# Expert-phase weight buffering: a second extra split slot in place of two extra raw slots

A Trainium2 kernel in raw Bass, reviewed for correctness before it was run.

## The reference

~~~python
import jax, jax.numpy as jnp
from jax import lax
import numpy as np
D_MODEL = 1024
BATCH = 1
SEQ = 256
DEPTH = 2
HEAD_DIM = 64
SB_HEADS = (3 * D_MODEL) // (8 * HEAD_DIM)
FOX_HEADS = (3 * D_MODEL) // (8 * HEAD_DIM)
SB_DIM = SB_HEADS * HEAD_DIM
FOX_DIM = FOX_HEADS * HEAD_DIM
POOL_WINDOWS = (2, 4, 8, 16)
POOL_DIM = D_MODEL // 4
POOL_GROUP = POOL_DIM // len(POOL_WINDOWS)
MIX_DIM = SB_DIM + FOX_DIM + POOL_DIM
SPLIT_POINTS = [SB_DIM, 2 * SB_DIM, 3 * SB_DIM,
                3 * SB_DIM + FOX_DIM, 3 * SB_DIM + 2 * FOX_DIM, 3 * SB_DIM + 3 * FOX_DIM,
                3 * SB_DIM + 3 * FOX_DIM + FOX_HEADS]
C_IN = 3 * SB_DIM + 3 * FOX_DIM + FOX_HEADS + POOL_DIM
Q_BLOCK = 128
MEM_LEN = 256
XA_HEADS = 4
XA_HEAD_DIM = D_MODEL // XA_HEADS
D_FF = ((8 * D_MODEL // 3 + 255) // 256) * 256
N_EXPERTS = 8
TOP_K = 2
MOE_BLOCK = 256
N_DENSE = (DEPTH + 1) // 2
N_MOE = DEPTH // 2
EPS = 1e-6
kernel_name = 'hymba_sb_fox_pool_moe_trunk'
def rmsnorm(x, g):
    xf = x.astype(jnp.float32)
    y = xf * lax.rsqrt(jnp.mean(xf * xf, axis=-1, keepdims=True) + EPS)
    return (y * g.astype(jnp.float32)).astype(x.dtype)
def _heads(t, n):
    b, s, _ = t.shape
    return t.reshape(b, s, n, HEAD_DIM).transpose(0, 2, 1, 3)
def _merge_blocks(o):
    nb, b, h, q, dh = o.shape
    return o.transpose(1, 0, 3, 2, 4).reshape(b, nb * q, h * dh)
def stick_breaking_attention(q, k, v):
    _, _, s_len, dh = q.shape
    scale = dh ** -0.5
    s_idx = jnp.arange(s_len)
    def block(i):
        t0 = i * Q_BLOCK
        qb = lax.dynamic_slice_in_dim(q, t0, Q_BLOCK, axis=2)
        z = jnp.einsum('bhqd,bhsd->bhqs', qb, k).astype(jnp.float32) * scale
        t_idx = t0 + jnp.arange(Q_BLOCK)
        mask = s_idx[None, :] < t_idx[:, None]
        log_beta = jax.nn.log_sigmoid(z)
        log_keep = jnp.where(mask, log_beta - z, 0.0)
        later = lax.cumsum(log_keep, axis=3, reverse=True) - log_keep
        w = jnp.where(mask, jnp.exp(log_beta + later), 0.0)
        return jnp.einsum('bhqs,bhsd->bhqd', w.astype(v.dtype), v)
    return _merge_blocks(lax.map(block, jnp.arange(s_len // Q_BLOCK)))
def forgetting_attention(q, k, v, log_f_cum):
    _, _, s_len, dh = q.shape
    scale = dh ** -0.5
    s_idx = jnp.arange(s_len)
    def block(i):
        t0 = i * Q_BLOCK
        qb = lax.dynamic_slice_in_dim(q, t0, Q_BLOCK, axis=2)
        cq = lax.dynamic_slice_in_dim(log_f_cum, t0, Q_BLOCK, axis=2)
        logits = (jnp.einsum('bhqd,bhsd->bhqs', qb, k).astype(jnp.float32) * scale
                  + cq[..., :, None] - log_f_cum[..., None, :])
        t_idx = t0 + jnp.arange(Q_BLOCK)
        mask = s_idx[None, :] <= t_idx[:, None]
        p = jax.nn.softmax(jnp.where(mask, logits, -jnp.inf), axis=-1)
        return jnp.einsum('bhqs,bhsd->bhqd', p.astype(v.dtype), v)
    return _merge_blocks(lax.map(block, jnp.arange(s_len // Q_BLOCK)))
def multiscale_pool(u, pool_w, pool_scale):
    _, s_len, _ = u.shape
    pos = jnp.arange(s_len)
    outs = []
    for g, win in enumerate(POOL_WINDOWS):
        ug = u[..., g * POOL_GROUP:(g + 1) * POOL_GROUP].astype(jnp.float32)
        cs = jnp.cumsum(ug, axis=1)
        cs_prev = jnp.pad(cs, ((0, 0), (win, 0), (0, 0)))[:, :s_len]
        count = jnp.minimum(pos + 1, win).astype(jnp.float32)[None, :, None]
        r = ((cs - cs_prev) / count - ug).astype(u.dtype)
        outs.append(r @ pool_w[g])
    return jnp.concatenate(outs, axis=-1) * pool_scale
def hybrid_mixer(hn, w_in, b_forget, pool_w, pool_scale, w_out):
    proj = hn @ w_in
    sq, sk, sv, fq, fk, fv, f_logit, u = jnp.split(proj, SPLIT_POINTS, axis=-1)
    sb = stick_breaking_attention(_heads(sq, SB_HEADS), _heads(sk, SB_HEADS), _heads(sv, SB_HEADS))
    log_f = jax.nn.log_sigmoid((f_logit + b_forget).astype(jnp.float32))
    log_f_cum = jnp.cumsum(log_f, axis=1).transpose(0, 2, 1)
    fox = forgetting_attention(_heads(fq, FOX_HEADS), _heads(fk, FOX_HEADS), _heads(fv, FOX_HEADS), log_f_cum)
    pool = multiscale_pool(u, pool_w, pool_scale)
    return jnp.concatenate([sb, fox, pool], axis=-1) @ w_out
def memory_cross_attention(hn, mn, wq, wkv, wo):
    b, s_len, _ = hn.shape
    m_len = mn.shape[1]
    q = (hn @ wq).reshape(b, s_len, XA_HEADS, XA_HEAD_DIM)
    k, v = jnp.split(mn @ wkv, 2, axis=-1)
    k = k.reshape(b, m_len, XA_HEADS, XA_HEAD_DIM)
    v = v.reshape(b, m_len, XA_HEADS, XA_HEAD_DIM)
    logits = jnp.einsum('bqhd,bmhd->bhqm', q, k).astype(jnp.float32) * (XA_HEAD_DIM ** -0.5)
    p = jax.nn.softmax(logits, axis=-1)
    o = jnp.einsum('bhqm,bmhd->bqhd', p.astype(v.dtype), v).reshape(b, s_len, D_MODEL)
    return o @ wo
def swiglu(h, w_gate, w_up, w_down):
    return (jax.nn.silu(h @ w_gate) * (h @ w_up)) @ w_down
def moe_swiglu(h, router_w, w_gate, w_up, w_down):
    b, s_len, d = h.shape
    xf = h.reshape(-1, d)
    n_tok = xf.shape[0]
    n_pairs = n_tok * TOP_K
    logits = (xf @ router_w).astype(jnp.float32)
    top_val, top_idx = lax.top_k(logits, TOP_K)
    gates = jax.nn.softmax(top_val, axis=-1)
    e_flat = top_idx.reshape(-1)
    tok_flat = jnp.repeat(jnp.arange(n_tok), TOP_K)
    g_flat = gates.reshape(-1)
    order = jnp.argsort(e_flat)
    e_s, tok_s, g_s = e_flat[order], tok_flat[order], g_flat[order]
    counts = jnp.bincount(e_flat, length=N_EXPERTS)
    padded = ((counts + MOE_BLOCK - 1) // MOE_BLOCK) * MOE_BLOCK
    start = jnp.cumsum(counts) - counts
    pend = jnp.cumsum(padded)
    pstart = pend - padded
    dest = pstart[e_s] + (jnp.arange(n_pairs) - start[e_s])
    n_blocks = -(-n_pairs // MOE_BLOCK) + N_EXPERTS
    n_rows = n_blocks * MOE_BLOCK
    buf_tok = jnp.zeros((n_rows,), jnp.int32).at[dest].set(tok_s.astype(jnp.int32))
    buf_g = jnp.zeros((n_rows,), jnp.float32).at[dest].set(g_s)
    blk_e = jnp.clip(jnp.searchsorted(pend, jnp.arange(n_blocks) * MOE_BLOCK, side='right'), 0, N_EXPERTS - 1)
    xs = xf[buf_tok].reshape(n_blocks, MOE_BLOCK, d)
    def expert_block(args):
        xb, e = args
        return swiglu(xb, w_gate[e], w_up[e], w_down[e])
    ys = lax.map(expert_block, (xs, blk_e)).reshape(n_rows, d)
    ys = ys * buf_g[:, None].astype(ys.dtype)
    out = jnp.zeros((n_tok, d), h.dtype).at[buf_tok].add(ys)
    return out.reshape(b, s_len, d)
def setup_inputs(seed: int = 0) -> dict:
    key = jax.random.key(seed)
    ks = jax.random.split(key, 26)
    f32 = jnp.float32
    def nrm(k, shape, fan_in):
        return jax.random.normal(k, shape, f32) * (fan_in ** -0.5)
    def gain(k, shape):
        return 1.0 + 0.05 * jax.random.normal(k, shape, f32)
    return {
        'x': jax.random.normal(ks[0], (BATCH, SEQ, D_MODEL), f32),
        'mem': jax.random.normal(ks[1], (BATCH, MEM_LEN, D_MODEL), f32),
        'mix_norm_pre': gain(ks[2], (DEPTH, D_MODEL)),
        'mix_norm_post': gain(ks[3], (DEPTH, D_MODEL)),
        'w_in': nrm(ks[4], (DEPTH, D_MODEL, C_IN), D_MODEL),
        'b_forget': 2.0 + 0.5 * jax.random.normal(ks[5], (DEPTH, FOX_HEADS), f32),
        'pool_w': nrm(ks[6], (DEPTH, len(POOL_WINDOWS), POOL_GROUP, POOL_GROUP), POOL_GROUP),
        'pool_scale': 1.0 + 0.1 * jax.random.normal(ks[7], (DEPTH, POOL_DIM), f32),
        'w_out': nrm(ks[8], (DEPTH, MIX_DIM, D_MODEL), MIX_DIM),
        'xa_norm_pre': gain(ks[9], (DEPTH, D_MODEL)),
        'xa_norm_post': gain(ks[10], (DEPTH, D_MODEL)),
        'mem_norm': gain(ks[11], (DEPTH, D_MODEL)),
        'xa_wq': nrm(ks[12], (DEPTH, D_MODEL, D_MODEL), D_MODEL),
        'xa_wkv': nrm(ks[13], (DEPTH, D_MODEL, 2 * D_MODEL), D_MODEL),
        'xa_wo': nrm(ks[14], (DEPTH, D_MODEL, D_MODEL), D_MODEL),
        'ffn_norm_pre': gain(ks[15], (DEPTH, D_MODEL)),
        'ffn_norm_post': gain(ks[16], (DEPTH, D_MODEL)),
        'dense_w_gate': nrm(ks[17], (N_DENSE, D_MODEL, D_FF), D_MODEL),
        'dense_w_up': nrm(ks[18], (N_DENSE, D_MODEL, D_FF), D_MODEL),
        'dense_w_down': nrm(ks[19], (N_DENSE, D_FF, D_MODEL), D_FF),
        'router_w': nrm(ks[20], (N_MOE, D_MODEL, N_EXPERTS), D_MODEL),
        'moe_w_gate': nrm(ks[21], (N_MOE, N_EXPERTS, D_MODEL, D_FF), D_MODEL),
        'moe_w_up': nrm(ks[22], (N_MOE, N_EXPERTS, D_MODEL, D_FF), D_MODEL),
        'moe_w_down': nrm(ks[23], (N_MOE, N_EXPERTS, D_FF, D_MODEL), D_FF),
    }
def reference(x, mem, mix_norm_pre, mix_norm_post, w_in, b_forget, pool_w, pool_scale, w_out,
              xa_norm_pre, xa_norm_post, mem_norm, xa_wq, xa_wkv, xa_wo,
              ffn_norm_pre, ffn_norm_post, dense_w_gate, dense_w_up, dense_w_down,
              router_w, moe_w_gate, moe_w_up, moe_w_down):
    h = x
    for i in range(DEPTH):
        a = hybrid_mixer(rmsnorm(h, mix_norm_pre[i]), w_in[i], b_forget[i], pool_w[i], pool_scale[i], w_out[i])
        h = h + rmsnorm(a, mix_norm_post[i])
        c = memory_cross_attention(rmsnorm(h, xa_norm_pre[i]), rmsnorm(mem, mem_norm[i]),
                                   xa_wq[i], xa_wkv[i], xa_wo[i])
        h = h + rmsnorm(c, xa_norm_post[i])
        hn = rmsnorm(h, ffn_norm_pre[i])
        j = i // 2
        if i % 2 == 0:
            f = swiglu(hn, dense_w_gate[j], dense_w_up[j], dense_w_down[j])
        else:
            f = moe_swiglu(hn, router_w[j], moe_w_gate[j], moe_w_up[j], moe_w_down[j])
        h = h + rmsnorm(f, ffn_norm_post[i])
    return h
_drawn_inputs = setup_inputs
def setup_inputs(seed=0):
    import zlib
    import numpy as np
    out = dict(_drawn_inputs(seed))
    spreads = {}
    factors = {}
    for name, (base, spread) in spreads.items():
        noise = np.random.default_rng([zlib.crc32(name.encode()), seed]).standard_normal(out[name].shape)
        drawn = base * np.exp(spread * noise) if base else spread * noise
        out[name] = __import__('jax').numpy.asarray(drawn.astype(out[name].dtype))
    for name, factor in factors.items():
        out[name] = (out[name] * factor).astype(out[name].dtype)
    return out
~~~

## The kernel before

This version passed the check below.

Parts that the change does not touch are left out, as marked.

~~~python
from contextlib import ExitStack, nullcontext
import numpy as np
import concourse.bass as bass
from concourse import mybir
ALU = mybir.AluOpType
ACT = mybir.ActivationFunctionType
AX_X = mybir.AxisListType.X
F32 = mybir.dt.float32
F32R = mybir.dt.float32r
I32 = mybir.dt.int32
U32 = mybir.dt.uint32
P = 128
D = 1024
SEQ = 256
DEPTH = 2
KT = D // P
TT = SEQ // P
HD = 64
HEADS = 6
MIX = HEADS * HD
PAIRS = HEADS // 2
XH = 4
XHD = D // XH
FF = 2816
FFC = 256
STEPS = FF // FFC
FPS = FFC // P
EXPERTS = 8
WINDOWS = (2, 4, 8, 16)
PAD = WINDOWS[-1]
SMALL_DMAS = 2 + DEPTH * len(WINDOWS)
HALF = 512
BANKS = 8
LOW = -1.0e30
TRI = P + SEQ
RAW = 6
MORE = 2
SPLIT = 3
AHEAD = SPLIT + 1
PIECE = KT * FFC
PIECE_DMAS = 1
NORMS = 7
PIECES = 30
MIXER = 3 * STEPS
HALF_BLOCK = P // 2
WIDE = 2 * FFC
WIDE_STEPS = 6
GROUPS = 4
STRAIGHT = {0: 3, 5: 3}
WIDE_SLOTS = {3: P + P // 4, 4: SEQ}
MOST = {1: HALF_BLOCK, 2: P, **WIDE_SLOTS}
TAKEN = 2 * FF // P
FILLED = TAKEN - 2 * WIDE_STEPS
STAGES = [("mixT", 4), ("u", 2), ("f", 1), ("fqk", 6), ("sqk", 6), ("pool", 2), ("v", 6), ("out", 8),
          ("memT", 4), ("xk", 8), ("xv", 8), ("xaT", 4), ("xq", 8), ("xo", 8), ("ffT", 4)]
COUNT = dict(STAGES)
TURNED_BEFORE = {("out", 6): "memT", ("xv", 2): "xaT"}
ORDER = [(name, i) for name, count in STAGES if name not in TURNED_BEFORE.values() for i in range(count)]
for _before, _name in TURNED_BEFORE.items():
    _at = ORDER.index(_before)
    ORDER[_at:_at] = [(_name, i) for i in range(COUNT[_name])]
SPLIT_STAGES = ("mixT", "pool", "memT", "xaT", "ffT")
MIXED_IN_ORDER = [k for k in range(KT) if k % PAIRS < PAIRS - 1 or k >= 2 * PAIRS] + [PAIRS - 1, 2 * PAIRS - 1]
PIECE_STAGES = ("u", "fqk", "sqk", "v", "out", "xk", "xv", "xq", "xo")
PIECE_TILES = [(name, i) for name in PIECE_STAGES for i in range(0, COUNT[name], 2)]
assert len(PIECE_TILES) == PIECES
PER_LAYER = len(ORDER)
NORMED = ("out", "xo")
def splits(layer, name):
    return name in SPLIT_STAGES and (layer, name) != (DEPTH - 1, "ffT")
def movers():
    who = [0]
    for layer in range(DEPTH):
        who += [1 if splits(layer, name) or name in NORMED else (i + 1) % 2 for name, i in ORDER]
    return who
MOVER = movers()
C_IDENT, C_EPS, C_FIRST = 0, 128, 132
C_IOTA, C_TWICE, C_FOLD, C_KEPT = 132, 388, 516, 644
C_TRI, C_NEG, C_ONES = 644, 772, 900
C_STRICT, C_MIN, C_CAUSAL = 1156, 1540, 1924
C_INV, C_END = 2308, 2820
G_MIX, G_XA, G_MEM, G_FF, G_POOL, G_ROWS = 0, 16, 32, 48, 64, 68
GAIN_OF = {"mixT": G_MIX, "xaT": G_XA, "memT": G_MEM, "ffT": G_FF}
C_MOE = (DEPTH - 1) * (PIECES + MIXER) + PIECES
TOTAL = C_MOE + MIXER * EXPERTS
# ... lines 86 to 93 left out
def lay_out(given):
    pieces = np.zeros((TOTAL, P, PIECE), np.float32)
    def put(c, block):
        pieces[c].reshape(P, -1, block.shape[1])[:] = block.reshape(-1, P, block.shape[1]).transpose(1, 0, 2)
    fox, pool = 3 * MIX, 6 * MIX + HEADS
    for layer in range(DEPTH):
        w_in, w_kv = given["w_in"][layer], given["xa_wkv"][layer]
        of_stage = {"u": w_in[:, pool:], "fqk": w_in[:, fox:fox + 2 * MIX], "sqk": w_in[:, 0:2 * MIX],
                    "out": given["w_out"][layer], "xk": w_kv[:, 0:D], "xv": w_kv[:, D:],
                    "xq": given["xa_wq"][layer], "xo": given["xa_wo"][layer]}
        sb, forgetting = w_in[:, 2 * MIX:3 * MIX], w_in[:, 5 * MIX:6 * MIX]
        of_stage["v"] = np.concatenate([sb, forgetting], axis=1)
        for p, (stage, i) in enumerate(PIECE_TILES):
            put(layer * (PIECES + MIXER) + p, of_stage[stage][:, i // 2 * FFC:(i // 2 + 1) * FFC])
# ... lines 108 to 143 left out
        c[64 * (g % 2):64 * (g % 2) + 64, col:col + SEQ] = 1.0 / np.minimum(np.arange(SEQ) + 1, w)
    c[:, C_EPS] = 1e-6
    c[:, C_TWICE:C_TWICE + P] = i == 2 * (j % HALF_BLOCK)
    c[:, C_FOLD:C_FOLD + P] = (i == j + 1) & (j % 2 == 0)
    return c
def build(nc, a, out, consts_dram):
    with ExitStack() as ctx:
        def sb(name, shape, dt=F32):
            return ctx.enter_context(nc.sbuf_tensor(name, shape, dt))
        def sem(name):
            return ctx.enter_context(nc.semaphore(name))
        banks = ctx.enter_context(nc.psum_tensor("banks", [P, BANKS, HALF], F32))
        raw = sb("raw", [P, RAW, PIECE])
        w_high = sb("w_high", [P, SPLIT, PIECE], F32R)
        w_low = sb("w_low", [P, SPLIT, PIECE], F32R)
        rows = sb("rows", [P, 2, 2 * KT * SEQ], F32R)
        res = sb("res", [P, TT, D])
        cst = sb("cst", [P, C_KEPT])
        eT = sb("eT", [P, GROUPS, SEQ], F32R)
        hT_high, hT_low = eT[:, 0:FPS, :], eT[:, FPS:2 * FPS, :]
        f_high, f_low = (eT[:, i, 0:KT * HEADS].rearrange("p (k h) -> p k h", k=KT) for i in range(2))
        gcols = sb("gcols", [P, G_ROWS])
        stats = sb("stats", [P, 3, 2 * NORMS * DEPTH])
        small = sb("small", [P, 328])
        count_i = sb("count_i", [P, EXPERTS], I32)
        topi = sb("topi", [P, TT, 8], U32)
        with ExitStack() as before_experts:
            xn = before_experts.enter_context(nc.sbuf_tensor("xn", [P, TT, D], F32))
            phase = before_experts.enter_context(nc.sbuf_tensor("phase", [P, 9 * D], F32))
            early = before_experts.enter_context(nc.sbuf_tensor("early", [P, C_END - C_KEPT], F32))
            poolw = before_experts.enter_context(nc.sbuf_tensor("poolw", [P, DEPTH, 2, P], F32))
            w_forget = before_experts.enter_context(nc.sbuf_tensor("w_forget", [P, DEPTH, KT, HEADS], F32))
            h_res = before_experts.enter_context(nc.sbuf_tensor("h_res", [P, TT, D], F32))
        xn_low = sb("xn_low", [P, TT, D], F32R)
        xn_high = sb("xn_high", [P, TT, D], F32R)
        place = sb("place", [P, TT, SEQ], F32R)
        eT_low = sb("eT_low", [P, GROUPS, SEQ], F32R)
        after_heads = sb("after_heads", [P, 4096])
        fold = sb("fold", [P, P], F32R)
        high_more = sb("high_more", [P, PIECE], F32R)
        low_more = sb("low_more", [P, PIECE], F32R)
        raw_more = sb("raw_more", [P, MORE, PIECE])
        kept = nc.dram_tensor("kept", (SEQ, D), F32, kind="Internal").ap()
        ident = cst[:, C_IDENT:C_IDENT + P]
        neg_tri = early[:, C_TRI - C_KEPT:C_TRI + P - C_KEPT]
        neg_ones = early[:, C_NEG - C_KEPT:C_NEG + P - C_KEPT]
        ones = early[:, C_ONES - C_KEPT:C_ONES + SEQ - C_KEPT]
        strict = early[:, C_STRICT - C_KEPT:C_STRICT + TRI - C_KEPT]
        low_min = early[:, C_MIN - C_KEPT:C_MIN + TRI - C_KEPT]
        causal = early[:, C_CAUSAL - C_KEPT:C_CAUSAL + TRI - C_KEPT]
        iota = cst[:, C_IOTA:C_IOTA + SEQ]
        inv_count = early[:, C_INV - C_KEPT:C_INV + 2 * SEQ - C_KEPT].rearrange("p (c t) -> p c t", c=2)
        twice = cst[:, C_TWICE:C_TWICE + P]
        fold_plain = cst[:, C_FOLD:C_FOLD + P]
        eps = cst[:, C_EPS:C_EPS + 1]
        def low_rows(half, columns):
            return (eT, eT_low)[half][:, 0:columns // P, P:2 * P]
        def in_blocks(t):
            return t.rearrange("p (g n) -> p g n", n=P)
        def view(t, at, *dims):
            n = int(np.prod(dims))
            flat = t[:, at:at + n]
            if len(dims) == 1:
                return flat
            if len(dims) == 2:
                return flat.rearrange("p (a b) -> p a b", a=dims[0])
            return flat.rearrange("p (a b c) -> p a b c", a=dims[0], b=dims[1])
        def plain(t):
            return t.bitcast(F32)
        (x_high, x_low), (mix_high, mix_low) = (
            [view(rows[:, i, :], j * KT * SEQ, KT, SEQ) for j in range(2)] for i in range(2))
        x_high_f, x_low_f = plain(x_high), plain(x_low)
        qkT = view(phase, 0, 12, SEQ)
        vals = view(phase, 3072, TT, 2 * MIX)
        fox_p = view(phase, 4608, 2, TRI)
        fox_pT = view(phase, 5376, 2, TRI)
        sb_l = view(phase, 6144, 2, TRI)
        sb_keep = view(phase, 6912, 2, TRI)
        sb_w = view(phase, 7680, 2, TRI)
        forget = view(phase, 8448, 3, SEQ)
        mem_n = view(phase, 0, TT, D)
# ... lines 225 to 282 left out
        gpost_in = sem("gpost_in")
        raw_in = [sem(f"raw_in{s}") for s in range(RAW + MORE)]
        h_kept, h_back = sem("h_kept"), sem("h_back")
        high_ready = sem("high_ready")
# ... lines 287 to 349 left out
        def wait_used(eng, layer, c, r):
            start = first_piece(layer)
            p = c - start - SPLIT
            if p < 0:
                if layer:
# ... lines 355 to 359 left out
            if p >= PIECES or not isinstance(r, int) or r:
                eng.wait_ge(mixed, r * RAW + (c - SPLIT - before_mixer(layer) + 1))
        def weights(at, *dims):
            return view(w_high[:, at, :], 0, *dims), view(w_low[:, at, :], 0, *dims)
        def parts_before(layer, stage):
            return (2 * COUNT["out"] + 2 * TT) * layer + (*NORMED, "y").index(stage) * COUNT["out"]
# ... lines 366 to 379 left out
        def plain_tile(move, layer, stage, i):
# ... lines 381 to 401 left out
            return move(dst[:, i % 2, cols], src)
        c_moe = C_MOE
        def width(s):
            return of_step(s) * FFC
        def wait_mixed(eng, c):
            eng.wait_ge(mixed, MIXER + (c - c_moe + 1))
        def step_at(e, s):
            return STEPS + WIDE_STEPS * e + s
# ... lines 410 to 445 left out
                            return
                        rest = "_".join(str(groups) for groups in classes[1:])
                        eng.br_cond(tokens < MOST[classes[0]] + 1, f"{name}_class{classes[0]}_{e}", f"{name}_of{rest}_{e}")
                    choose(f"of{rest}", classes[1:])
                if here > 1:
                    choose(f"under{here}", list(range(1, here)))
                choose(f"over{here}", list(range(here + 1, GROUPS + 1)))
                for groups in range(1, GROUPS + 1):
                    if groups != here:
                        with nc.body(f"{name}_class{groups}_{e}", parent=before, valid_engines=[eng.engine]):
                            back = eng.mark_branch_hint_location()
                            back = do(e, groups) or back
                            eng.br(f"{name}_next{e}").branch_hint(back)
            nc.switch_bb(f"{name}_done")
        def blocks_of(s):
            return width(s) // P
        def bank_wide(half, s, j):
            return 4 + j + (half * blocks_of(s) if s == WIDE_STEPS - 1 else 0)
        def taken_at(e, half, s, j):
            return TAKEN * e + 2 * WIDE // P * s + half * blocks_of(s) + j + 1
        def filled_at(e, half, s, j):
            return FILLED * e + 2 * (WIDE // P - 1) * s + half * (blocks_of(s) - 1) + j + 1
        sums_up = view(after_heads, D, WIDE // P, SEQ)
        silu_wide = view(after_heads, 2048, WIDE // P, SEQ)
        def own_rows(h):
            return slice(HD * (h % 2), HD * (h % 2) + HD)
        def decay_rows(h, at):
            first_row = HD - HD * (h % 2) + at
            return slice(first_row, first_row + HEADS)
        def head_bank(layer, b):
            return banks[:, (tile(layer, "pool") + b) % BANKS, :]
        def cross_bank(layer, b):
            return banks[:, (tile(layer, "xq") + b) % BANKS, :]
        def halves_of_output(dst, blocks):
            if blocks == 1:
                return [(dst[:, 0, j * HALF:(j + 1) * HALF], banks[:, j, :]) for j in range(2)]
            return [(dst[:, j, :], banks[:, 2 * j:2 * j + 2, :].rearrange("p a b -> p (a b)")) for j in range(2)]
        more_split = c_moe + SPLIT
        def split_slot(c):
            return c % SPLIT if c < more_split else (SPLIT, *((more_split + i) % SPLIT for i in range(SPLIT)))[(c - more_split) % AHEAD]
        def high_at(c):
            return w_high[:, split_slot(c), :] if split_slot(c) < SPLIT else high_more[:, :]
        def low_at(c):
            return w_low[:, split_slot(c), :] if split_slot(c) < SPLIT else low_more[:, :]
        def weights_of(c, *dims):
            return view(high_at(c), 0, *dims), view(low_at(c), 0, *dims)
        more_from = c_moe + RAW
        ring = list(range(RAW, RAW + MORE)) + [(more_from + i) % RAW for i in range(RAW)]
        def slot(c):
            return c % RAW if c < more_from else ring[(c - more_from) % len(ring)]
        def raw_at(c):
            return raw[:, slot(c), :] if slot(c) < RAW else raw_more[:, slot(c) - RAW, :]
        h_last = view(raw_at(TOTAL), 0, TT, D)
        gpost_last = raw_at(TOTAL + 1)[:, 0:D]
        def wait_loaded(eng, c, r=0):
            loads = r + c // RAW + 1
            if c >= more_from:
                loads = (c - more_from) // len(ring) + 1 + len(range(slot(c), more_from, RAW) if slot(c) < RAW else ())
            eng.wait_ge(raw_in[slot(c)], loads * (16 * PIECE_DMAS))
        counts = {}
        chosen_in = {name: [] for name in ("act", "dve", "pe")}
        block = ctx.enter_context(nc.Block())
        @block.sync
        def _(sp):
            for t in range(TT):
                sp.dma_start(h_res[:, t, :], a["x"][0, t * P:(t + 1) * P, :]).then_inc(x_in[t], 16)
            sp.dma_start(cst[:, 0:C_FIRST], consts_dram[:, 0:C_FIRST]).then_inc(ident_in, 16)
            def load_gpost(layer, q):
                if q == 0:
                    sp.wait_ge(sb_mix, PAIRS * (layer + 1))
                    sp.wait_ge(fox_mix, PAIRS * (layer + 1))
                else:
                    sp.wait_ge(h_ready, TT * (3 * layer + q))
                name = ("mix_norm_post", "xa_norm_post", "ffn_norm_post")[q]
                dst = gpost if (layer, q) != (DEPTH - 1, 2) else gpost_last
                sp.dma_start(dst, a[name][layer:layer + 1, :].to_broadcast([P, D])).then_inc(gpost_in, 16)
            def keep_h():
                for t in range(TT):
                    sp.wait_ge(h_ready, TT * (3 * DEPTH - 2) + TT)
                    sp.dma_start(kept[t * P:(t + 1) * P, :], h_res[:, t, :]).then_inc(h_kept, 16)
                sp.wait_ge(rank_full, 1)
                sp.wait_ge(xn_ready, TT * 3 * DEPTH)
                sp.wait_ge(h_kept, TT * 16)
            def load(c, r=0, n=None):
                if c == more_from:
                    keep_h()
                if c >= more_from + MORE:
                    sp.wait_ge(low_ready, c - len(ring) + 1)
                elif RAW <= c < more_from:
                    sp.wait_ge(low_ready, r * RAW + (c - RAW + 1))
                src = a["pieces"][bass.ds(n + c, 1), :, :].rearrange("o p n -> p (o n)") if n is not None else a["pieces"][c]
                sp.dma_start(raw_at(c), src).then_inc(raw_in[slot(c)], 16)
            def mixer(c):
                load(c)
# ... lines 540 to 544 left out
            for layer in range(DEPTH):
                for p in range(PIECES):
                    if (layer, p) == (0, SPLIT):
                        sp.dma_start(cst[:, C_FIRST:C_KEPT], consts_dram[:, C_FIRST:C_KEPT]).then_inc(consts_in, 16)
                        sp.dma_start(early[:, :], consts_dram[:, C_KEPT:C_END]).then_inc(consts_in, 16)
# ... lines 550 to 641 left out
        def _(act):
# ... lines 643 to 709 left out
            def split_behind(layer, stage, i=None):
                i = COUNT[stage] - 2 if i is None else i
                split(layer, first_piece(layer) + PIECE_TILES.index((stage, i)) + SPLIT)
            def head_front(layer, i):
                n = HEADS * layer + i
# ... lines 715 to 763 left out
            def take_hidden(c, r, n, first=False):
                act.wait_ge(hidden_ready, n + 1)
                if not first:
                    act.wait_ge(mixed, r * RAW + (c + 3 - before_mixer(0)))
                move(hT_high, hidden).then_inc(hT_half, 1)
            def silu(c, r, n, blocks):
                act.wait_ge(mixed, r * RAW + (c + 1 - before_mixer(0)))
                act.activation(silu_g.rearrange("p b f -> p (b f)")[:, 0:blocks * FFC], banks[:, 4, 0:blocks * FFC],
                               ACT.Silu).then_inc(silu_ready, 1)
            def step(layer, c, r, n, blocks, ahead=(0, 1, 2)):
                def split_next(i):
                    if i in ahead:
                        split(layer, c + i + SPLIT, r)
                split_next(0)
                silu(c, r, n, blocks)
                split_next(1)
                take_hidden(c, r, n, 2 not in ahead)
                split_next(2)
            def square_output(layer, c):
                for t in range(TT):
                    if t == 0:
                        act.wait_ge(y_half, 1)
                    else:
                        act.wait_ge(mixed, c + 1 - before_mixer(layer))
                    for hh in range(2):
                        if hh:
                            act.wait_ge(y_taken, 2 * t + 1)
                        rms_part(norm(layer, 5), t, hh, 2, banks[:, 2 * t + hh, :])
            def dense(layer, c):
                step(layer, c, 0, 0, 2, (0, 1))
                step(layer, c + 2, 0, 1, 2)
                with act.Fori(0, (STEPS - 3) // 2) as k:
                    for j in range(2):
                        step(layer, c + 5 + 3 * j, k, k * 2 + (2 + j), 2)
                step(layer, c + MIXER - 4, 0, STEPS - 1, 2)
                act.preload_act_table_set("natural_log_exp_and_others")
                square_output(layer, c + MIXER - 1)
            def take_gathered(e, tokens, columns, at):
                def some(groups):
                    for d in columns:
                        act.wait_ge(gathered, KT * e + d + 1)
                        dst = rows[:, e % 2, d * 2 * SEQ:(d + 1) * 2 * SEQ]
                        dst = dst.rearrange("p (s h) -> p h s" if groups == 1 else "p (h s) -> p h s", h=2)
                        src = banks[:, at(d), :].rearrange("p (h s) -> p h s", h=2)
                        some_slots = slice(0, groups * HALF_BLOCK)
                        move(dst[:, :, some_slots], src[:, :, some_slots]).then_inc(x_ready, 1)
                with act.If(tokens < HALF_BLOCK + 1):
                    some(1)
                with act.Else():
                    some(GROUPS)
            def ahead(c):
                c += AHEAD
                if c < c_moe + MIXER * EXPERTS:
                    if c > more_split:
                        wait_mixed(act, c - AHEAD)
                    wait_loaded(act, c)
                    move(high_at(c), raw_at(c)).then_inc(high_ready, 1)
            def wide_expert(e, groups):
                slots = slice(0, WIDE_SLOTS[groups])
                following = counts["act"][e + 1] if e + 1 < EXPERTS else None
                def take_silu(s):
                    act.wait_ge(block_taken, taken_at(e, 0, s, blocks_of(s) - 1))
                    whole = silu_wide[:, 0:blocks_of(s), slots]
                    act.activation(whole, whole, ACT.Silu).then_inc(silu_ready, 1)
                def take_hidden(s):
                    act.wait_ge(hidden_ready, step_at(e, s) + 1)
                    if s:
                        wait_mixed(act, piece(e, "down", s - 1, 1 if of_step(s) == 2 else 0))
                    parts = slice(0, blocks_of(s))
                    move(eT_high[:, parts, slots], silu_wide[:, parts, slots]).then_inc(hT_half, 1)
                act.nop().then_inc(rows_out, 2 * WIDE_STEPS)
                for s in range(WIDE_STEPS):
                    for i in range(of_step(s)):
                        ahead(piece(e, "gate", s, i))
                    take_silu(s)
                    for i in range(of_step(s)):
                        ahead(piece(e, "up", s, i))
                    if s:
                        ahead(piece(e, "down", s - 1, 0))
                    take_hidden(s)
                    if following is not None and 1 <= s <= 4:
                        take_gathered(e + 1, following, (2 * s - 2, 2 * s - 1), lambda d: 6 + d % 2)
                    if s:
                        ahead(piece(e, "down", s - 1, 1))
                act.wait_ge(spread_full, e + 1)
                move(spread.rearrange("p a b -> p (a b)"), banks[:, 4, :]).then_inc(spread_ready, 1)
                wait_mixed(act, piece(e, "down", WIDE_STEPS - 1))
                move(*halves_of_output(y_sb, 2)[0]).then_inc(y_act, 1)
                ahead(piece(e, "down", WIDE_STEPS - 1))
            def expert(e, groups):
                if groups > 2:
                    return wide_expert(e, groups)
                blocks, stacked = (groups + 1) // 2, groups % 2
# ... lines 857 to 922 left out
            for layer in range(DEPTH):
# ... lines 924 to 929 left out
                if layer:
                    split(layer - 1, first_piece(layer) - 1 + SPLIT)
                if layer == 0:
                    act.wait_ge(forget_in, 16)
                move(f_high, w_forget[:, layer, :, :]).then_inc(forget_high, 1)
                if layer == 0:
                    for c in range(1, SPLIT):
                        split(0, c)
                take_all(layer, "u")
# ... lines 939 to 949 left out
                take_all(layer, "v", 0, 3)
                take(layer, "v", 3)
                head_front(layer, 0)
                split_behind(layer, "v", 2)
                head_front(layer, 1)
                take_all(layer, "v", 4, last_split=False)
                heads(layer)
                split_behind(layer, "v")
                take_all(layer, "out")
                take_all(layer, "xk", 0, 2)
                pre(layer, 1)
                take_all(layer, "xk", 2)
                take_all(layer, "xv")
                take_all(layer, "xq", 0, 5)
                take(layer, "xq", 5)
                cross_front(layer, 0)
                cross_front(layer, 1)
                split_behind(layer, "xq", 4)
                take_all(layer, "xq", 6, last_split=False)
                xa_heads(layer)
                split_behind(layer, "xq")
                take_all(layer, "xo", last_split=False)
                pre(layer, 2)
                take_all(layer, "ffT")
                if layer == 0:
                    split_behind(layer, "xo")
                c = first_piece(layer) + PIECES
                if layer == 0:
                    dense(0, c)
                else:
                    for t in range(TT):
                        act.wait_ge(row_gained, t + 1)
                        move(xn_high[:, t, :], xn[:, t, :]).then_inc(row_high, 1)
                    act.wait_ge(gap_ready, 1)
                    act.activation(egap[:, :], gap[:, :], ACT.Exp).then_inc(gap_exp, 1)
                    split_behind(layer, "xo")
                    act.wait_ge(rank_ready, 1)
                    counts["act"] = [count_of(act, 0)]
                    take_gathered(0, counts["act"][0], (0, 1, 2, 4, 6), lambda d: d)
                    ahead(c_moe - 1)
                    experts(act, "act", expert)
                    act.preload_act_table_set("natural_log_exp_and_others")
                    leave = act.mark_branch_hint_location()
                    for t in range(TT):
                        act.wait_ge(sum_added, 4 * (EXPERTS - 1) + 2 * (t + 1))
                        rms(norm(layer, 5), t, res)
            for t in range(TT):
                act.wait_ge(h_ready, TT * (3 * DEPTH - 1) + t + 1)
                act.dma_start(out[0, t * P:(t + 1) * P, :], h_last[:, t, :]).then_inc(out_done, 16)
            act.wait_ge(out_done, TT * 16)
            act.br("act_done").branch_hint(leave)
            other_classes(act, "act", expert)
        @block.vector
        def _(dve):
            steps = [0]
            def chain(ins):
                steps[0] += 1
                ins.then_inc(dve_step, 1)
                dve.wait_ge(dve_step, steps[0])
            def inv_rms(n, t):
                dve.wait_ge(rms_ready, 2 * n + t + 1)
                return stats[:, 2, 2 * n + t:2 * n + t + 1]
            def normed(n, t, dst, src):
                return dve.tensor_scalar(dst[:, t, :], src[:, t, :], inv_rms(n, t), None, ALU.mult)
            def pre(layer, q):
                for t in range(TT):
                    normed(norm(layer, 2 * q), t, xn, h_res).then_inc(xn_ready, 1)
            def give_gain(dst, src, at, post=gpost):
                return dve.tensor_tensor(dst, src, post[:, at], ALU.mult)
            def add_to_rows(t, rows, inv, h=h_res):
                dve.scalar_tensor_tensor(out=h[:, t, :], in0=rows, scalar=inv, in1=h[:, t, :], op0=ALU.mult,
                                         op1=ALU.add).then_inc(h_ready, 1)
            def move(out_, in_, scale=1.0):
                return dve.tensor_scalar(out_, in_, scale, None, ALU.mult)
            def low(out_, in_, high, gain=None):
                if gain is None:
                    return dve.tensor_tensor(out_, in_, plain(high), ALU.subtract)
                return dve.scalar_tensor_tensor(out=out_, in0=in_, scalar=gain, in1=plain(high), op0=ALU.mult,
                                                op1=ALU.subtract)
            def split(layer, c, r=0):
                dve.wait_ge(high_ready, r * RAW + (c + 1))
                low(low_at(c), raw_at(c), high_at(c)).then_inc(low_ready, 1)
            def take(layer, stage, i):
# ... lines 1033 to 1062 left out
            def split_behind(layer, stage, i=None):
                i = COUNT[stage] - 2 if i is None else i
                split(layer, first_piece(layer) + PIECE_TILES.index((stage, i)) + SPLIT)
            def decay(layer):
                fl, fa, fc = (forget[0:HEADS, r, :] for r in range(3))
# ... lines 1068 to 1139 left out
            def product(c, r, n, blocks):
                dve.wait_ge(silu_ready, n + 1)
                dve.wait_ge(mixed, r * RAW + (c + 2 - before_mixer(0)))
                if not isinstance(n, int) or n:
                    dve.wait_ge(hT_ready, n)
# ... lines 1145 to 1151 left out
            def step(layer, c, r, n, blocks, ahead=(0, 1, 2)):
                def split_next(i):
                    if i in ahead:
                        split(layer, c + i + SPLIT, r)
                split_next(0)
                product(c, r, n, blocks)
# ... lines 1158 to 1187 left out
            def ahead(c):
                c += AHEAD
                if c < c_moe + MIXER * EXPERTS:
                    dve.wait_ge(high_ready, c + 1)
                    low(low_at(c), raw_at(c), high_at(c)).then_inc(low_ready, 1)
# ... lines 1193 to 1369 left out
            for layer in range(DEPTH):
# ... lines 1371 to 1375 left out
                if layer:
                    split(layer - 1, first_piece(layer) - 1 + SPLIT)
                dve.wait_ge(forget_high, layer + 1)
                low(f_low, w_forget[:, layer, :, :], f_high).then_inc(forget_low, 1)
                if layer == 0:
                    for c in range(1, SPLIT):
                        split(0, c)
                    dve.wait_ge(ident_in, 16)
# ... lines 1384 to 1391 left out
                        ins = dve.tensor_scalar(router[:, k, :], router[:, k, :], gcols[:, g:g + 1], None, ALU.mult)
                    ins.then_inc(router_ready, 1)
                take_all(layer, "sqk")
                take_all(layer, "pool")
                take_all(layer, "v", 0, 3)
                take(layer, "v", 3)
                head_front(layer, 0)
                split_behind(layer, "v", 2)
                head_front(layer, 1)
                take_all(layer, "v", 4, last_split=False)
                heads(layer)
                split_behind(layer, "v")
                take_all(layer, "out")
                take_all(layer, "xk", 0, 2)
                pre(layer, 1)
                take_all(layer, "xk", 2)
                take_all(layer, "xv")
                take_all(layer, "xq", 0, 5)
                take(layer, "xq", 5)
                cross_front(layer, 0)
                cross_front(layer, 1)
                split_behind(layer, "xq", 4)
                take_all(layer, "xq", 6, last_split=False)
                xa_heads(layer)
                split_behind(layer, "xq")
                take_all(layer, "xo", last_split=False)
                pre(layer, 2)
                take_all(layer, "ffT")
                if layer == 0:
                    split_behind(layer, "xo")
                c = first_piece(layer) + PIECES
                if layer == 0:
                    dense(0, c)
                else:
                    route_rows()
                    route()
                    split_behind(layer, "xo")
                    counts["dve"] = [count_of(dve, 0)]
                    take_gathered(counts["dve"][0], (3, 5, 7))
                    ahead(c_moe - 1)
                    experts(dve, "dve", expert)
                    leave = dve.mark_branch_hint_location()
                    dve.wait_ge(gpost_in, 16 * 3 * DEPTH)
                    gained_rows = (inner.rearrange("p a b -> p (a b)"), y_sb[:, 0, :])
                    for t in range(TT):
                        for hh in range(2):
                            add_share(EXPERTS - 1, 2 * t + hh)
                        dve.wait_ge(sum_added, 4 * (EXPERTS - 1) + 2 * (t + 1))
                        give_gain(gained_rows[t], res[:, t, :], slice(0, D), gpost_last).then_inc(gained, 1)
                    for t in range(TT):
                        inv = inv_rms(norm(layer, 5), t)
                        dve.wait_ge(gained, t + 1)
                        dve.wait_ge(h_back, TT * 16)
                        add_to_rows(t, gained_rows[t], inv, h_last)
            dve.br("dve_done").branch_hint(leave)
            other_classes(dve, "dve", expert)
        @block.tensor
        def _(pe):
            def bank(n):
                if n >= BANKS:
                    m = n - BANKS
                    pe.wait_ge((tile_act, tile_dve)[MOVER[m]], MOVER[:m + 1].count(MOVER[m]))
                return banks[:, n % BANKS, :]
            def wait_turned(layer, stage, k):
                if k % 2 == 0:
                    pe.wait_ge(tile_dve, MOVER[:tile(layer, stage, k // 2) + 1].count(1))
            def product(dst, stay, move, start, stop, stacked=False):
                if stacked:
                    pe.matmul(dst, stay[0], move[0], start=start, stop=False, skip_group_check=True)
                    return pe.matmul(dst, stay[0], move[1], start=False, stop=stop, skip_group_check=True)
                pe.matmul(dst, stay[0], move[0], start=start, stop=False, skip_group_check=True)
                pe.matmul(dst, stay[0], move[1], start=False, stop=False, skip_group_check=True)
                return pe.matmul(dst, stay[1], move[0], start=False, stop=stop, skip_group_check=True)
            def parts(pair, *at):
                return [t[at] for t in pair]
            x_parts = (x_high, x_low)
            mix_parts = (mix_high, mix_low)
            every = slice(None)
            def turn_stage(layer, stage, src, ready, count):
# ... lines 1471 to 1480 left out
            def pieces(layer, stage, tokens=None, x=x_parts, turned=None, of=None):
                for i in range(COUNT[stage]) if of is None else of:
# ... lines 1483 to 1487 left out
                    if i % 2 == 0:
                        c = first_piece(layer) + PIECE_TILES.index((stage, i))
                        pe.wait_ge(high_ready, c + 1)
                        pe.wait_ge(low_ready, c + 1)
                        wt = weights(c % SPLIT, KT, FFC)
                    dst = bank(n)[:, 0:FFC]
                    cols = slice((i % 2) * P, (i % 2 + 1) * P)
# ... lines 1495 to 1624 left out
            def step(c, at, n, begin=False):
                gate_or_up(c, at, 0, before=n)
                gate_or_up(c + 1, (at + 1) % SPLIT, 1, before=n)
                down(c + 2, (at + 2) % SPLIT, n - 1, begin)
            def gather(e, columns, at):
                pe.wait_ge(place_ready, TT * (e + 1))
# ... lines 1631 to 1890 left out
_INS = ["x", "mem", "mix_norm_post", "pool_w", "xa_norm_post", "ffn_norm_pre", "ffn_norm_post"]
def kernel(**inputs):
# ... lines 1893 to 1897 left out
    for name, arr in {**{name: given[name] for name in _INS}, **lay_out(given)}.items():
        arr = np.ascontiguousarray(arr)
        arrays[f"in_{name}_dram"] = arr
        aps[name] = nc.dram_tensor(f"in_{name}_dram", arr.shape, mybir.dt.from_np(arr.dtype), kind="ExternalInput").ap()
    table = constants()
    arrays["in_constants_dram"] = table
    consts = nc.dram_tensor("in_constants_dram", table.shape, F32, kind="ExternalInput").ap()
    out = nc.dram_tensor("out_0_dram", (1, SEQ, D), F32, kind="ExternalOutput").ap()
# ... lines 1906 to 1909 left out
~~~

## The change

In the expert phase, each weight piece is loaded raw and then split by ScalarE and VectorE into a high and a low part for the matmuls. The change moves 16 KiB per partition from the raw ring (`MORE` 2 to 0) to the split ring, so `high_more` and `low_more` each hold `EXTRA = 2` pieces. Splitting can then run `AHEAD = 5` pieces in front of the matmuls. Two `ahead` calls before the first expert fill the extra slots, and total SBUF use stays the same.

~~~diff
--- before.py
+++ after.py
@@ -33,11 +33,12 @@
 BANKS = 8
 LOW = -1.0e30
 TRI = P + SEQ
 RAW = 6
-MORE = 2
+MORE = 0
 SPLIT = 3
-AHEAD = SPLIT + 1
+EXTRA = 2
+AHEAD = SPLIT + EXTRA
 PIECE = KT * FFC
 PIECE_DMAS = 1
 NORMS = 7
 PIECES = 30
@@ -179,11 +180,10 @@
         place = sb("place", [P, TT, SEQ], F32R)
         eT_low = sb("eT_low", [P, GROUPS, SEQ], F32R)
         after_heads = sb("after_heads", [P, 4096])
         fold = sb("fold", [P, P], F32R)
-        high_more = sb("high_more", [P, PIECE], F32R)
-        low_more = sb("low_more", [P, PIECE], F32R)
-        raw_more = sb("raw_more", [P, MORE, PIECE])
+        high_more = sb("high_more", [P, EXTRA, PIECE], F32R)
+        low_more = sb("low_more", [P, EXTRA, PIECE], F32R)
         kept = nc.dram_tensor("kept", (SEQ, D), F32, kind="Internal").ap()
         ident = cst[:, C_IDENT:C_IDENT + P]
         neg_tri = early[:, C_TRI - C_KEPT:C_TRI + P - C_KEPT]
         neg_ones = early[:, C_NEG - C_KEPT:C_NEG + P - C_KEPT]
@@ -481,21 +481,21 @@
                 return [(dst[:, 0, j * HALF:(j + 1) * HALF], banks[:, j, :]) for j in range(2)]
             return [(dst[:, j, :], banks[:, 2 * j:2 * j + 2, :].rearrange("p a b -> p (a b)")) for j in range(2)]
         more_split = c_moe + SPLIT
         def split_slot(c):
-            return c % SPLIT if c < more_split else (SPLIT, *((more_split + i) % SPLIT for i in range(SPLIT)))[(c - more_split) % AHEAD]
+            return c % SPLIT if c < more_split else (*range(SPLIT, AHEAD), *((more_split + i) % SPLIT for i in range(SPLIT)))[(c - more_split) % AHEAD]
         def high_at(c):
-            return w_high[:, split_slot(c), :] if split_slot(c) < SPLIT else high_more[:, :]
+            return w_high[:, split_slot(c), :] if split_slot(c) < SPLIT else high_more[:, split_slot(c) - SPLIT, :]
         def low_at(c):
-            return w_low[:, split_slot(c), :] if split_slot(c) < SPLIT else low_more[:, :]
+            return w_low[:, split_slot(c), :] if split_slot(c) < SPLIT else low_more[:, split_slot(c) - SPLIT, :]
         def weights_of(c, *dims):
             return view(high_at(c), 0, *dims), view(low_at(c), 0, *dims)
         more_from = c_moe + RAW
         ring = list(range(RAW, RAW + MORE)) + [(more_from + i) % RAW for i in range(RAW)]
         def slot(c):
             return c % RAW if c < more_from else ring[(c - more_from) % len(ring)]
         def raw_at(c):
-            return raw[:, slot(c), :] if slot(c) < RAW else raw_more[:, slot(c) - RAW, :]
+            return raw[:, slot(c), :]
         h_last = view(raw_at(TOTAL), 0, TT, D)
         gpost_last = raw_at(TOTAL + 1)[:, 0:D]
         def wait_loaded(eng, c, r=0):
             loads = r + c // RAW + 1
@@ -813,9 +813,9 @@
                     some(GROUPS)
             def ahead(c):
                 c += AHEAD
                 if c < c_moe + MIXER * EXPERTS:
-                    if c > more_split:
+                    if c >= more_split + EXTRA:
                         wait_mixed(act, c - AHEAD)
                     wait_loaded(act, c)
                     move(high_at(c), raw_at(c)).then_inc(high_ready, 1)
             def wide_expert(e, groups):
@@ -985,9 +985,10 @@
                     split_behind(layer, "xo")
                     act.wait_ge(rank_ready, 1)
                     counts["act"] = [count_of(act, 0)]
                     take_gathered(0, counts["act"][0], (0, 1, 2, 4, 6), lambda d: d)
-                    ahead(c_moe - 1)
+                    for n in range(EXTRA, 0, -1):
+                        ahead(c_moe - n)
                     experts(act, "act", expert)
                     act.preload_act_table_set("natural_log_exp_and_others")
                     leave = act.mark_branch_hint_location()
                     for t in range(TT):
@@ -1427,9 +1428,10 @@
                     route()
                     split_behind(layer, "xo")
                     counts["dve"] = [count_of(dve, 0)]
                     take_gathered(counts["dve"][0], (3, 5, 7))
-                    ahead(c_moe - 1)
+                    for n in range(EXTRA, 0, -1):
+                        ahead(c_moe - n)
                     experts(dve, "dve", expert)
                     leave = dve.mark_branch_hint_location()
                     dve.wait_ge(gpost_in, 16 * 3 * DEPTH)
                     gained_rows = (inner.rearrange("p a b -> p (a b)"), y_sb[:, 0, :])
~~~

## The check

The check is the build for the chip, then a run in the instruction-level simulator with its race detector on. The run must end, and the outputs must be finite and agree with the reference within bounds. The ways it can end:

A. it passes
B. a data race: two accesses to the same memory (SBUF, PSUM or DRAM) that nothing orders, a PSUM bank conflict among them
C. a semaphore race: a wait that different increments can meet, or an increment or clear that is not ordered with a wait and can change what the wait sees
D. deadlock or hang: instructions wait on each other for ever, whether the build finds the cycle, the simulator stops, or the run times out
E. NaN or inf turns up in an output or on the way
F. wrong values: finite, but they differ from the reference by more than the check allows
G. a read of memory that was never written or still holds another tile's data, or an access out of bounds
H. the build refuses the kernel: no space, an operand or instruction that the hardware rules do not allow, or a check of the builder such as low-precision accumulation
I. the chip stops the program with an error

## The review, before the run

Constants: `C_MOE` = 93, `more_split` = 96, `more_from` = 99, `TOTAL` = 357. One piece is 8 KiB per partition.

**Raw ring.** `ring` becomes [3,4,5,0,1,2], so `slot(c)` equals `c % 6` throughout. For c = 99, `wait_loaded` gives 1 + len(range(3, 99, 6)) = 17 loads, which matches 99 // 6 + 1. `load(c)` waits for `low_ready` ≥ c − 5, so piece c − 6 is already split. Safe.

**Split ring.** Pieces 96 to 100 take slots 3, 4, 0, 1, 2. Pieces 93 to 95 hold slots 0, 1, 2, so every reuse is five pieces apart. ScalarE waits `wait_mixed(act, c - AHEAD)` from c = 98, and its first wait is for piece 93, the old owner of slot 0. Pieces 96 and 97 enter fresh slots. VectorE follows through `high_ready`. Safe.

**Progress.** `ahead(c)` still waits on the piece it is called with, as before. Loads 96 to 98 need only `low_ready` up to 93, and piece 92 is split during the `xo` takes. The two prologue calls match on both engines. No cycle found.

**Build.** The buffers sum to 32 KiB before and after. Indexing of the three-dimensional `high_more` and `low_more` is consistent, and the `raw_more` branch is removed.

**End of kernel.** `h_last` and `gpost_last` stay in raw slots 3 and 4. The load of `h_last` and the call that loads `gpost_last` are not shown; a wait written with `len(ring)` would adapt.

**Aliasing with `before_experts`, the place that deserves the least trust.** That stack closes before `xn_low` and the later tensors are allocated, so they reuse its bytes. Offsets from the start of the region are:
- Early tensors: `xn` 0, `phase` 8192, `early` 45056, `poolw` 53760, `w_forget` 55808, and `h_res` 56192 to 64384.
- Late tensors: `xn_low` 0, `xn_high` 8192, `place` 16384, `eT_low` 18432, `after_heads` 22528, `fold` 38912, `high_more` 39424.

Before the change, `high_more` ended at 47616, `low_more` at 55808, and `raw_more` ran from 55808 to 72192. Only `raw_more` lay over `h_res`. Its first write was `load(99)`, and `keep_h()` precedes that load. `keep_h()` copies `h_res` to `kept` and ends with `sp.wait_ge(h_kept, TT * 16)`.

After the change, `high_more` is 39424 to 55808 and `low_more` is 55808 to 72192. `low_more[:, 0]` (55808 to 64000) covers most of `h_res`, and `low_more[:, 1]` covers its last 384 bytes.

`high_more[:, 1]` now lies over constants and `poolw`. ScalarE writes it after `rank_ready`, long after the layer 1 heads and pool, so that part looks ordered. `w_forget` was last read by VectorE itself, after `forget_high`.

`h_res` is different, because a DMA reads it: `sp.dma_start(kept[...], h_res[:, t, :]).then_inc(h_kept, 16)`. The new writer is VectorE, in the prologue `ahead(c_moe - 2)`, which runs `low(low_at(96), ...)`.
- VectorE waits only for `high_ready` ≥ 97.
- ScalarE raised that after `wait_loaded(act, 96)`. That is load 17 of slot 0, issued by sync before it reaches `keep_h()`.
- The only visible wait on `h_kept` is sync's own. It gates load 99, which ScalarE first waits for at `ahead(c_moe + 1)`, two pieces too late.
- The `xn_ready` and `rank_full` waits only hold sync back. They give VectorE no edge from the DMA.

The old layout gave no compute engine a reason to wait on `h_kept`, so such a wait in the omitted lines is unlikely. In time, the copy probably finishes during routing, so values might come out right. Even so, no semaphore path orders the DMA's read before VectorE's write, and a happens-before detector should report it. VectorE would need `h_kept` ≥ 32 before its first write to `low_more`.

**Numerics.** The split and the matmul order are unchanged.

Chances: A 11%, B 79%, C 2%, D 2%, E 1%, F 2%, G 1%, H 2%, I 0%.

Forecast: B

## The result

The version failed with a data race.

~~~text
RaceCondition: Single-core race (core 0)
WRITE(low_more) without proper synchronization with prior op READ(h_res) that updates h_kept to 16, but this WRITE only waited on h_kept >= 0. The prior op is SDMA packets on HWDGE queue of SP (qSPDynamicHW) engines 0,1,2,3,4,5,6,7,8,9,10,11,12,13,14,15 (#111 on engine 0).
Prior Instruction I-271 :  SP DMACopy wait:S[h_ready]>=10 out=[dt.float32@kept_set:[[1024, 128], [1, 1024]]] in=[dt.float32@h_res_set:[[2048, 128], [1, 1024]]] queue=qSPDynamicHW mode=Copy oob_is_err=True cce_op=AluOpType.bypass single_packet=False ant_dge_precooked=True  update:S[h_kept]+=16
Current Instruction I-8937 : DVE TensorTensor wait:S[high_ready]>=97 out=[dt.float32r@low_more_set:[[4096, 128], [1, 2048]]] in=[dt.float32@raw_set:[[12288, 128], [1, 2048]], dt.float32@high_more_set:[[4096, 128], [1, 2048]]] op=AluOpType.subtract  update:S[low_ready]++1
~~~

## The repair

A later version passed the same check. Against the failing version:

~~~diff
--- before.py
+++ after.py
@@ -980,18 +980,19 @@
                     for t in range(TT):
                         act.wait_ge(row_gained, t + 1)
                         move(xn_high[:, t, :], xn[:, t, :]).then_inc(row_high, 1)
                     act.wait_ge(gap_ready, 1)
                     act.activation(egap[:, :], gap[:, :], ACT.Exp).then_inc(gap_exp, 1)
                     split_behind(layer, "xo")
                     act.wait_ge(rank_ready, 1)
                     counts["act"] = [count_of(act, 0)]
                     take_gathered(0, counts["act"][0], (0, 1, 2, 4, 6), lambda d: d)
+                    act.wait_ge(h_kept, TT * 16)
                     for n in range(EXTRA, 0, -1):
                         ahead(c_moe - n)
                     experts(act, "act", expert)
                     act.preload_act_table_set("natural_log_exp_and_others")
                     leave = act.mark_branch_hint_location()
                     for t in range(TT):
                         act.wait_ge(sum_added, 4 * (EXPERTS - 1) + 2 * (t + 1))
                         rms(norm(layer, 5), t, res)
             for t in range(TT):
@@ -1423,18 +1424,19 @@
                 c = first_piece(layer) + PIECES
                 if layer == 0:
                     dense(0, c)
                 else:
                     route_rows()
                     route()
                     split_behind(layer, "xo")
                     counts["dve"] = [count_of(dve, 0)]
                     take_gathered(counts["dve"][0], (3, 5, 7))
+                    dve.wait_ge(h_kept, TT * 16)
                     for n in range(EXTRA, 0, -1):
                         ahead(c_moe - n)
                     experts(dve, "dve", expert)
                     leave = dve.mark_branch_hint_location()
                     dve.wait_ge(gpost_in, 16 * 3 * DEPTH)
                     gained_rows = (inner.rearrange("p a b -> p (a b)"), y_sb[:, 0, :])
                     for t in range(TT):
                         for hh in range(2):
                             add_share(EXPERTS - 1, 2 * t + hh)
~~~

## Which parts matter

Each of these was run through the same check:

- only the part of the repair at lines 989 to 989 (from `for n in range(EXTRA, 0, -1):`) of the failing version: passed the check
- only the part of the repair at lines 1432 to 1432 (from `for n in range(EXTRA, 0, -1):`) of the failing version: passed the check

## Why

The change moved `low_more` onto memory that a DMA may still be reading. The tensors of `before_experts` (`xn`, `phase`, `early`, `poolw`, `w_forget`, `h_res`) are released before `xn_low` and the later tensors are allocated, so the two groups share bytes. Counting the declared sizes from the start of that region, `h_res` lies at 56192 to 64384 per partition.

Before the change, `high_more` and `low_more` were one piece each and ended at 55808. Only `raw_more` (55808 to 72192) lay over `h_res`. Its first write was the load of piece 99 by sync. In `load`, `if c == more_from: keep_h()` comes first, and `keep_h` ends with `sp.wait_ge(h_kept, TT * 16)`. So sync, the first engine to overwrite `h_res`, had itself waited for the copy out of it.

After the change both buffers hold two pieces. `high_more` ends at 55808 and `low_more` takes 55808 to 72192, so `low_more[:, 0]` covers all of row tile 0 of `h_res` and most of tile 1. The first writer there is now VectorE.

The message follows from the prologue:
- `ahead(c_moe - 2)` with `AHEAD = 5` gives piece 93 − 2 + 5 = 96, whose split slot is 3, which is `low_more[:, 0]`.
- VectorE waits for `high_ready` ≥ 97 and writes, which is the printed `DVE TensorTensor wait:S[high_ready]>=97`.
- ScalarE raised that value after `wait_loaded` for piece 96. Sync queues that load before it reaches `keep_h` at piece 99, so the chain carries nothing about `h_kept`.
- The prior read is the `kept` copy of tile 0. It waits for `h_ready` ≥ 2·4 + 2 = 10 and raises `h_kept` to 16. VectorE had "only waited on h_kept >= 0".

The message stops at the first pair. By the same arithmetic the write of piece 96 also overlaps tile 1, and the write of piece 97 reaches its last 384 bytes.

The repair adds two waits for `h_kept` ≥ 32, one on ScalarE and one on VectorE, each just before its prologue loop. Both `kept` copies must have completed for the count to reach 32. Each wait passed the check alone, so either is enough and the pair is redundant.
- The VectorE wait orders the racing writer directly. ScalarE's own writes go to `high_more`, which ends below `h_res`, so they need no such wait. The pass with this part alone agrees with that.
- The ScalarE wait works through `high_ready`. ScalarE increments it for piece 96 only after its own wait on `h_kept`, and VectorE cannot pass `high_ready` ≥ 97 before that increment.

This is a cure and not a silencing: the write cannot start until the reads are complete. It adds no cycle. `keep_h` issues its copies on `h_ready` ≥ 10, which VectorE has already given before routing. The loads before piece 99 need `low_ready` only up to 93, and pieces up to 95 are split before the new waits.

The evidence does not show whether the copy would really have been overtaken, since the detector reports missing order, not damaged values. The message prints no byte offsets, so the exact extent of the overlap rests on the allocation order.

## On a chip

The hazard is real on a chip: the Trainium skill's architecture overview calls unsynchronised concurrent access to the same memory a real hazard, and a late copy would put split weights into `kept` in place of residual rows. In the sync code shown, the copy can be issued once `h_ready` reaches 10, with the routing work still ahead of VectorE's write, so it would probably finish in time; no chip run is shown.

## The review in hindsight

The review was right in letter and cause. The deciding step was to lay out both allocation groups in bytes and see that "`low_more[:, 0]` (55808 to 64000) covers most of `h_res`". It then asked who now writes those bytes first, and found that "The only visible wait on `h_kept` is sync's own". The message names the same pair, `low_more` against `h_res`, and the same semaphore, and its `high_ready` ≥ 97 is the value the review derived. The remedy it proposed, VectorE waiting for `h_kept` ≥ 32, is one half of the repair, and that half passed alone.

There is one slip of count. It says the gate on piece 99 comes at `ahead(c_moe + 1)`, "two pieces too late". The first unordered write is piece 96, three pieces before 99; two is the distance from piece 97. The conclusion does not depend on it.

## What to carry to other kernels

When a buffer that shares bytes with a released tensor is resized or reordered, recompute the offsets of every tensor after it and list again which new tensor lies over which old one. Then check that the first new write from each engine is ordered after every access to the old tensor in the shared bytes; a wait that sufficed when one engine wrote there does not by itself order another. For a DMA reader the order can come from its full completion count, waited on directly or through a semaphore that an engine raises after waiting on it; each of these two forms passed the check here.
